# A change to a kernel

A Trainium2 kernel in raw Bass. Each change is traced through the code before it is run; then its result is given, and at the end why.

## The inputs

From the reference program:

~~~python
D_MODEL = 1024
BATCH = 1
SEQ = 1024
DEPTH = 1
HEAD_DIM = 64
NSA_HEADS = 4
NSA_KV_HEADS = 1
NSA_GROUP = NSA_HEADS // NSA_KV_HEADS
CMP_BLOCK = 32
CMP_STRIDE = 16
SEL_BLOCK = 32
SEL_TOPK = 4
WINDOW = 512
FORCE_SCORE = 1.0e4
S5_WIDTH = 256
S5_GROUP = 16
S5_GROUPS = S5_WIDTH // S5_GROUP
S5_STATE = 64
SB_HEADS = 4
D_FF = 2048
CONV_WIDTH = 3
Q_BLOCK = 128
NORM_EPS = 1e-6
NEG_INF = -1e30
N_BRANCHES = 3
NSA_Q = NSA_HEADS * HEAD_DIM
NSA_KV = NSA_KV_HEADS * HEAD_DIM
SB_WIDTH = SB_HEADS * HEAD_DIM
OFF_NSA_Q = 0
OFF_CMP = OFF_NSA_Q + NSA_Q
OFF_SEL = OFF_CMP + 2 * NSA_KV
OFF_WIN = OFF_SEL + 2 * NSA_KV
OFF_NSA_G = OFF_WIN + 2 * NSA_KV
OFF_S5 = OFF_NSA_G + NSA_HEADS * 3
OFF_SB = OFF_S5 + S5_WIDTH
OFF_MG = OFF_SB + 3 * SB_WIDTH
IN_COLS = OFF_MG + N_BRANCHES * D_MODEL
kernel_name = 'hybrid_nsa_s5_stickbreak_convffn'
~~~

The reference program's inputs, by name, type and shape:

~~~text
x: float32 [1, 1024, 1024]
norm_mix: float32 [1, 1024]
w_in: float32 [1, 1024, 4748]
nsa_q_gain: float32 [1, 64]
nsa_k_gain: float32 [1, 3, 64]
cmp_pe: float32 [1, 32, 64]
cmp_wk: float32 [1, 1, 32, 64, 64]
cmp_wv: float32 [1, 1, 32, 64, 64]
s5_a_re: float32 [1, 16, 64]
s5_a_im: float32 [1, 16, 64]
s5_log_dt: float32 [1, 16]
s5_b_re: float32 [1, 16, 64, 16]
s5_b_im: float32 [1, 16, 64, 16]
s5_c_re: float32 [1, 16, 16, 64]
s5_c_im: float32 [1, 16, 16, 64]
s5_d: float32 [1, 16, 16]
s5_w_glu: float32 [1, 256, 256]
w_br_nsa: float32 [1, 256, 1024]
w_br_s5: float32 [1, 256, 1024]
w_br_sb: float32 [1, 256, 1024]
w_out: float32 [1, 1024, 1024]
norm_ffn: float32 [1, 1024]
w_up: float32 [1, 1024, 4096]
conv_w: float32 [1, 3, 4096]
conv_b: float32 [1, 4096]
w_down: float32 [1, 2048, 1024]
~~~

## The kernel

This version passes the check below. Parts that the changes do not touch are left out, as marked.

~~~python
from contextlib import ExitStack
import concourse.bass as bass
from concourse import mybir
F32 = mybir.dt.float32
F32R = mybir.dt.float32r
BF16 = mybir.dt.bfloat16
I32 = mybir.dt.int32
ALU = mybir.AluOpType
ACT = mybir.ActivationFunctionType
AX = mybir.AxisListType
P = 128
D = 1024
L = 1024
KC = D // P
TB = L // P
HALF = 512
HD = 64
NH = 4
N_CMP = (L - 32) // 16 + 1
# ... lines 20 to 35 left out
OFF_SB, OFF_MG = 908, 1676
PANELS = [("col", OFF_S5), ("col", OFF_S5 + P)]
PANELS += [("col", OFF_SB + P * i) for i in range(4)]
PANELS += [("row", (OFF_SB + 512, 0)), ("row", (OFF_SB + 512, 1))]
P_S5MERGE = len(PANELS)
PANELS += [("merge", (1, j)) for j in range(4)]
P_NSAPROJ = len(PANELS)
PANELS += [("col", OFF_CMP), ("row", (OFF_Q, 0)), ("row", (OFF_Q, 1)),
           ("row", (OFF_SEL, 0)), ("row", (OFF_SEL, 1)), ("gates", OFF_G)]
PANELS += [("merge", (1, j)) for j in range(4, 8)]
P_SBMERGE = len(PANELS)
PANELS += [("merge", (2, j)) for j in range(8)]
P_NSAMERGE = len(PANELS)
PANELS += [("merge", (0, j)) for j in range(8)]
P_OUT = len(PANELS)
PANELS += [("out", (g, i)) for g in range(2) for i in range(4)]
NP = len(PANELS)
SLOT = 1280
def merge_panel(q):
    if q < 8:
        return P_S5MERGE + q if q < 4 else P_NSAPROJ + 6 + q - 4
    return (P_SBMERGE if q < 16 else P_NSAMERGE) + q % 8
def program(nc, x, norm_mix, w_in, nsa_q_gain, nsa_k_gain, cmp_pe, cmp_wk, cmp_wv,
            s5_a_re, s5_a_im, s5_log_dt, s5_b_re, s5_b_im, s5_c_re, s5_c_im, s5_d, s5_w_glu,
            w_br_nsa, w_br_s5, w_br_sb, w_out, norm_ffn, w_up, conv_w, conv_b, w_down, out, x2_dram):
    ctx = ExitStack()
    with ctx:
        def sb(name, shape, dt=F32, at=ctx):
            return at.enter_context(nc.sbuf_tensor(name, shape, dt))
        def sem(name):
            return ctx.enter_context(nc.semaphore(name))
        ps = ctx.enter_context(nc.psum_tensor("ps", [P, 8, HALF], F32))
        hTh = sb("hTh", [P, KC, L], F32R)
        hTl = sb("hTl", [P, KC, L], F32R)
        raw = sb("raw", [P, 2, SLOT])
        wh = sb("wh", [P, 2, SLOT], F32R)
        wl = sb("wl", [P, 2, SLOT], F32R)
        zero1 = sb("zero1", [P, 1])
        ident = sb("ident", [P, P])
# ... lines 75 to 86 left out
        gain1 = sb("gain1", [P, KC])
        gain2 = sb("gain2", [P, KC])
        qgain = sb("qgain", [P, HD])
        kgain = sb("kgain", [P, 3, HD])
        peT = sb("peT", [P, 32])
        convw = sb("convw", [P, 3, 32])
        convb = sb("convb", [P, 32])
        rowss = sb("rowss", [P, 3, TB])
        gates = sb("gates", [P, TB, 12])
        small = sb("small", [P, 512])
        mix = ExitStack()
        merged = sb("merged", [P, 8, L], at=mix)
        arena1 = sb("arena1", [P, 6144], at=mix)
        mixT = sb("mixT", [P, 2, L], at=mix)
        arena2 = sb("arena2", [P, 2048], at=mix)
# ... lines 102 to 114 left out
        xn = [arena1[:, 1024 * i:1024 * (i + 1)] for i in range(6)]
# ... lines 116 to 129 left out
        wglu = a3(2048, 512)
        base = [a3(2560, 256), a3(2816, 256)]
        btmp = [a3(3072 + 128 * i, 128) for i in range(4)]
        craw = [a3(3584, 128), a3(3712, 128)]
        braw = [a3(3840, 128), a3(3968, 128)]
        def sm(i, n=8):
            return small[:, 8 * i:8 * i + n]
        def er(k, ri):
            return small[:, 352 + 80 * ri + 8 * k:360 + 80 * ri + 8 * k]
# ... lines 139 to 148 left out
        STEPS = []
# ... lines 150 to 152 left out
        NS = len(STEPS)
        S5_ALONE = 6
        C_LAST = NS - 8
        BOTH, c = [], 0
        for e in range(S5_ALONE, 16):
            for part in (("tables", "tables2") if e % 2 == 0 else ()) + ("in", "scan", "out"):
                BOTH += [(part, e), ("sb", c)]
# ... lines 160 to 167 stand in the diff
        sq_tmp = arena1[:, 4096:6144]
        cmp_in = arena1[:, 0:32 * N_CMP].rearrange("p (l n) -> p l n", l=32)
        cmp_w = arena1[:, 2016:4064].rearrange("p (l e) -> p l e", l=32)
        q_tok = arena2[:, :].rearrange("p (t c) -> p t c", t=TB)
        kv_tok = a3(0, 2048).rearrange("p (t c) -> p t c", t=TB)
        kvcT = a3(2048, 1024)
# ... lines 174 to 182 left out
        stat = [a3(3784 + 128 * i, 128).rearrange("p (h c) -> p h c", h=NH) for i in range(2)]
        score = small[:, 164:308].rearrange("p (n c) -> p n c", n=4)
# ... lines 185 to 193 stand in the diff
                sems[name] = sem(name)
            return sems[name]
        def n_prod(kind, arg):
            if kind == "col":
                return 2
# ... lines 199 to 205 stand in the diff
        def n_elem(kind):
            return {"col": 1024, "row": 1024, "gates": 96, "merge": 1280, "out": 1024}[kind]
        prod_after, n = [], 0
        for kind, arg in PANELS:
            n += n_prod(kind, arg)
            prod_after.append(n)
# ... lines 212 to 253 left out
        for op in PLAN:
            if op[0] in ("max", "stat", "o"):
# ... lines 256 to 261 stand in the diff
            else:
# ... lines 263 to 272 stand in the diff
                dst = raw[:, p % 2, :]
                landing = S(f"w_in{p % 2}")
                if kind == "col":
                    eng.dma_start(dst[:, 0:1024].rearrange("p (k n) -> p k n", k=KC),
# ... lines 277 to 285 left out
                elif kind == "merge":
# ... lines 287 to 290 left out
                    eng.dma_start(dst[:, 1024:1280].rearrange("p (k n) -> p k n", k=2),
                                  w_mix[b][0, :, j * P:(j + 1) * P].rearrange("(k p) n -> p k n", p=P)
                                  ).then_inc(landing, 16)
                else:
                    g, i = arg
# ... lines 296 to 301 stand in the diff
                    eng.dma_start(cmp_w[HD:P], cmp_wv[0, 0].rearrange("l d e -> d l e")).then_inc(S("cmpw_in"), 16)
                if p == P_OUT + 1:
                    eng.wait_ge(S("mT_lo"), KC)
                    for hf in range(2):
                        eng.dma_start(merged[:, 4 * hf:4 * hf + 4, :],
# ... lines 307 to 315 left out
            eng.wait_ge(S("x2_part"), 16)
            for hf in range(2):
                eng.dma_start(x2_dram[hf * HALF:(hf + 1) * HALF, :].rearrange("(t p) d -> p t d", p=P),
                              merged[:, 4 * hf:4 * hf + 4, :]).then_inc(S("x2_saved"), 16)
# ... lines 320 to 346 left out
        def _(eng):
            seq = [0]
            def then(ins):
                seq[0] += 1
                ins.then_inc(S("pool_seq"), 1)
                eng.wait_ge(S("pool_seq"), seq[0])
            def select(out_, pattern, op, fill, base, mult):
                then(eng.affine_select(out=out_, in_=out_, pattern=pattern, compare_op=op, fill=fill,
                                       base=base, channel_multiplier=mult))
# ... lines 356 to 358 left out
            eng.tensor_copy(ident16[:, :], ident[:, :]).then_inc(S("ident_ready"), 1)
            then(eng.memset(row_even, 1.0))
            select(row_even, [[-32, 4]], ALU.is_ge, 0.0, 0, 1)
            eng.affine_select(out=row_even, in_=row_even, pattern=[[32, 4]], compare_op=ALU.is_ge, fill=0.0,
                              base=15, channel_multiplier=-1).then_inc(S("row_even"), 1)
            def split(p, n, s_in, v_in, s_hi, s_lo):
                eng.wait_ge(s_in, v_in)
                eng.tensor_tensor(wh[:, p, 0:n], raw[:, p, 0:n], zero1[:, 0:1].broadcast_to((P, n)),
                                  ALU.add).then_inc(s_hi[0], 1)
                eng.wait_ge(*s_hi)
                eng.tensor_tensor(wl[:, p, 0:n], raw[:, p, 0:n], wh[:, p, 0:n].bitcast(F32),
# ... lines 370 to 376 stand in the diff
            then(eng.memset(upper[:, :], -1.0))
# ... lines 378 to 403 left out
            eng.wait_ge(S("w_split"), P_NSAPROJ + 8)
# ... lines 405 to 436 left out
            for k in range(2):
                eng.wait_ge(S("prod"), prod_after[NP - 2 + k])
# ... lines 439 to 450 left out
        def _(eng):
            mm = eng.matmul
            def mm3(out_, ah, al, bh, bl, first, last):
# ... lines 454 to 472 stand in the diff
                s = p % 2
                for kc in range(KC) if part is None else (2 * part, 2 * part + 1):
                    w = slice(kc * P, (kc + 1) * P)
                    t = slice(hf * HALF, (hf + 1) * HALF)
                    ins = mm3(ps[:, bank, :], wh[:, s, w], wl[:, s, w], hTh[:, kc, t], hTl[:, kc, t],
                              kc == 0, kc == KC - 1)
                if part in (None, 3):
                    ins.then_inc(S("prod"), 1)
            def row_panels(p, bank_free):
                for i in range(2):
                    panel_ready(p + i)
                    s = (p + i) % 2
                    for b in range(4):
                        if i == 0:
                            bank_free(b)
                        for r in range(2):
                            tb = 2 * b + r
                            for k in range(4):
                                kc = 4 * i + k
# ... lines 492 to 495 left out
                        if i == 1:
                            ins.then_inc(S("prod"), 1)
                    if i == 0:
                        ins.then_inc(S("prod"), 1)
            def merge_piece(q, piece):
                p = merge_panel(q)
                s = p % 2
                b0 = 4 if q < 4 else 0
                if piece < 2:
                    panel_ready(p)
                    if q == 0:
                        eng.wait_ge(S("glu_sig"), 4)
                    else:
                        eng.wait_ge(S("th_done"), 2 * (q - 1) + piece + 1)
                    col_half(p, piece, b0 + piece)
                    return
                if q % 8 == 0:
                    eng.wait_ge(S("br_ready"), 2 * (q // 8 + 1))
                for hf in range(2):
                    if q == 0:
                        eng.wait_ge(S("glu_sig"), 4)
                    elif q == 16:
                        eng.wait_ge(S("br_read"), 32)
                        eng.wait_ge(S("on_read"), 2 * TB)
                    else:
                        eng.wait_ge(S("br_read"), 2 * (q - 1) + hf + 1)
                    for k in range(2):
                        w = slice(1024 + k * P, 1024 + (k + 1) * P)
                        t = slice(hf * HALF, (hf + 1) * HALF)
# ... lines 525 to 535 stand in the diff
                ins = eng.transpose(ps[:, 4, k * P:(k + 1) * P], bpack[k // 2][:, (k % 2) * P:(k % 2 + 1) * P],
                                    ident[:, :])
            ins.then_inc(S("s5T_ps"), 1)
            for k in range(4):
                ins = eng.transpose(ps[:, 5, k * P:(k + 1) * P], cpack[k // 2][:, (k % 2) * P:(k % 2 + 1) * P],
                                    ident[:, :])
            ins.then_inc(S("s5T_ps"), 1)
            def s5_in(e):
                i, hf = e // 2, e % 2
                m, j = i // 4, i % 4
                r = slice(32 * j, 32 * j + 32)
# ... lines 547 to 553 stand in the diff
                    ins = mm(ps[:, 4 + ri, :], bT[ri][r, m * P:(m + 1) * P],
# ... lines 555 to 567 left out
            for e in range(S5_ALONE + 1):
                s5_in(e)
                if e in (1, 2, 3, 4):
                    p = 1 + e
# ... lines 572 to 578 stand in the diff
                if e:
                    s5_out(e - 1)
            def sb_z(c):
                g, h, q, kb, c0, first, last = STEPS[c]
                r = slice(64 * (h % 2), 64 * (h % 2) + 64)
                if c == 0:
                    eng.wait_ge(S("main_free"), 16)
# ... lines 586 to 600 left out
            def sb_pv(c):
# ... lines 602 to 605 left out
                mm(ps[64 * (h % 2):64 * (h % 2) + 64, 2 + g % 2, c0:HALF], vS[:, kb, h * HD:(h + 1) * HD],
                   wt[c >= C_LAST][c % 2][:, c0:HALF], start=first, stop=last, skip_group_check=True).then_inc(S("pv_done"), 1)
# ... lines 608 to 626 left out
            eng.wait_ge(S("wglu_in"), 16)
# ... lines 628 to 639 left out
            for hf in range(2):
                eng.wait_ge(S("w_exp"), NS)
                col_half(p, hf, hf)
            def q_bank(b):
                if b < 2:
                    eng.wait_ge(S("main_free"), 17 + b)
                else:
                    eng.wait_ge(S("o_read"), 8)
# ... lines 648 to 662 stand in the diff
                for k in range(4):
                    t, c0 = 4 * (b % 2) + k, 128 * (b // 2)
                    ins = eng.transpose(ps[0:HD, 4 + b, k * P:(k + 1) * P], kv_tok[:, t, c0:c0 + HD], ident[:, :])
                ins.then_inc(S("kT_ps"), 1)
            eng.wait_ge(S("cmpw_in"), 32)
            eng.wait_ge(S("cmp_in"), 1)
            for b in range(2):
                r = slice(64 * b, 64 * b + 64)
                if b == 0:
                    eng.wait_ge(S("gates_ready"), 1)
                else:
                    eng.wait_ge(S("main_free"), 24)
# ... lines 675 to 678 left out
            eng.wait_ge(S("main_free"), 25)
            eng.transpose(ps[0:HD, 2, 0:N_CMP], kcn, ident[0:N_CMP, 0:N_CMP]
                          ).then_inc(S("kcmpT_ps"), 1)
            def fill(k):
# ... lines 683 to 707 left out
                ins.then_inc(S("prod"), 1)
# ... lines 709 to 722 left out
            for op in PLAN:
# ... lines 724 to 753 left out
                elif kind == "pvc":
# ... lines 755 to 757 left out
                    else:
                        eng.wait_ge(S("main_free"), 26)
# ... lines 760 to 846 left out
            for g in range(2):
                for i in range(4):
# ... lines 849 to 851 left out
                    for tb in range(TB):
                        if i == 0:
                            if g:
                                eng.wait_ge(S("x2_part"), tb + 1)
# ... lines 856 to 863 left out
                        for k in range(2):
                            kc = 2 * i + k
                            eng.wait_ge(S("mT_lo"), kc + 1)
                            t = slice(tb * P, (tb + 1) * P)
                            w = slice(k * HALF, (k + 1) * HALF)
                            ins = mm3(ps[:, tb, :], hTh[:, kc, t], hTl[:, kc, t], wh[:, s, w], wl[:, s, w],
                                      kc == 0, kc == KC - 1)
                        if i == 3:
                            ins.then_inc(S("prod"), 1)
# ... lines 873 to 886 stand in the diff
                            ins = mm3(ps[:, 4 * u + 2 * k + hf, :], wh[:, k, w], wl[:, k, w],
                                      hTh[:, kc, t], hTl[:, kc, t], kc == 0, kc == KC - 1)
# ... lines 889 to 916 left out
        def _(eng):
            seq = [0]
            def then(ins):
# ... lines 920 to 942 stand in the diff
                        if tb >= 6:
                            eng.wait_ge(S(tag + "ps"), 8)
                        eng.activation(xn[tb % 6], merged[:, tb, :], ACT.Square,
                                       accum_out=rowss[:, 0, tb:tb + 1]).then_inc(S(tag + "ss"), 1)
                    if tb:
# ... lines 948 to 982 stand in the diff
                eng.activation(th[:, hf * HALF:(hf + 1) * HALF], ps[:, hf + (4 if q < 4 else 0), :], ACT.Tanh, scale=0.5
                               ).then_inc(S("th_done"), 1)
            def sb_log(c):
                c0 = STEPS[c][4]
                a = zl[c >= C_LAST][c % 2][:, c0:HALF]
# ... lines 988 to 993 left out
            def sb_weight(c):
# ... lines 995 to 998 left out
                eng.activation(wt[c >= C_LAST][c % 2][:, c0:HALF], ps[:, c % 2, c0:HALF], ACT.Exp).then_inc(S("w_exp"), 1)
            for c in range(NS + 1):
# ... lines 1001 to 1006 left out
                if c == C_LAST:
# ... lines 1008 to 1012 left out
                    for k in range(4):
                        eng.wait_ge(S("glu_ps"), k + 1)
                        eng.activation(tm[k], ps[:, 4 + k, :], ACT.Sigmoid).then_inc(S("glu_sig"), 1)
                if c > C_LAST + 1:
                    for q, piece in MERGE_AT(c):
                        if piece < 2:
                            merge_gate(q, piece)
# ... lines 1020 to 1027 stand in the diff
                kind, n = op[0], op[1]
                if kind == "fill" and n % 10 in (3, 7):
                    merge_gate(4 + n // 10, n % 10 // 4)
# ... lines 1031 to 1057 left out
            for q in range(16, 24):
                for hf in range(2):
                    merge_gate(q, hf)
            eng.wait_ge(S("prod"), prod_after[P_OUT - 1])
# ... lines 1062 to 1068 stand in the diff
                    eng.wait_ge(S("act_done"), 2 * jj + (u - 1))
                eng.activation(conv[:, u, k, :], ps[:, 4 * u + 2 * k:4 * u + 2 * k + 2, :].rearrange("p a b -> p (a b)"),
                               ACT.Identity, bias=convb[:, bass.ds(j + 16 * k, 1)],
                               scale=convw[:, 2, bass.ds(j + 16 * k, 1)]).then_inc(S("tap2"), 1)
            def ffn_pair(jj, u, peeled):
# ... lines 1074 to 1078 left out
            eng.wait_ge(S("const_in"), 16 * 9)
# ... lines 1080 to 1084 left out
            for cg in range(32):
# ... lines 1086 to 1092 left out
                eng.activation(hTh[:, cg % 8, :], act[:, cg % 16, :], ACT.Copy).then_inc(S("dn_hi_x"), 1)
        @block.vector
        def _(eng):
            seq = [0]
            tt, ts, stt = eng.tensor_tensor, eng.tensor_scalar, eng.scalar_tensor_tensor
            def then(ins):
                seq[0] += 1
                ins.then_inc(S("dve_seq"), 1)
# ... lines 1101 to 1107 stand in the diff
                        ts(rowss[:, 1, tb:tb + 1], rowss[:, 0, tb:tb + 1], 1.0 / D, EPS, ALU.mult, ALU.add
                           ).then_inc(S(tag + "ms"), 1)
                    if tb:
                        t = tb - 1
                        eng.wait_ge(S(tag + "rt"), t + 1)
# ... lines 1113 to 1123 stand in the diff
                for k in range(2):
# ... lines 1125 to 1130 stand in the diff
            tt(sm(5), sm(4), sm(0), ALU.mult)
            then(tt(sm(6), sm(4), sm(1), ALU.mult))
            then(ts(sm(7), sm(6), 1.0 / TWO_PI, MAGIC, ALU.mult, ALU.add))
            ts(small[:, 217:218], small[:, 216:217], -1.0, 1.0, ALU.mult, ALU.add)
            then(ts(sm(7), sm(7), MAGIC, None, ALU.subtract))
            for part in (PI_A, PI_B, PI_C):
                then(stt(sm(6), sm(7), -part, sm(6), ALU.mult, ALU.add))
            then(ts(sm(8), sm(6), 0.5, None, ALU.mult))
# ... lines 1139 to 1145 stand in the diff
            tt(er(0, 1), sm(12), sm(13), ALU.mult)
            then(ts(sm(10), sm(14), -1.0, 1.0, ALU.mult, ALU.add))
            ts(sm(19), sm(19), -2.0, None, ALU.mult)
            ts(er(0, 1), er(0, 1), 2.0, None, ALU.mult)
# ... lines 1150 to 1178 left out
            for ri in range(2):
                for g in range(2):
                    r = slice(64 * g, 64 * g + 64)
                    ins = eng.tensor_copy(bpack[ri][r].rearrange("p (i g c) -> p i g c", g=2, c=16)[:, :, g, :],
                                          v3(btmp[2 * ri][r]))
                    for m in range(2):
                        ts(cpack[ri][:, m * P + g * 64:m * P + g * 64 + 64], craw[ri][:, m * 64:m * 64 + 64],
                           small[:, 216 + g:217 + g], None, ALU.mult)
# ... lines 1187 to 1208 stand in the diff
                t = slice(hf * HALF, (hf + 1) * HALF)
                src = ps[:, m % 4, :]
                if m < 4:
                    ins = eng.tensor_copy(uT[:, m // 2, t], src)
                elif m < 8:
                    ins = ts(qS[:, m // 2 - 2, t], src, SCALE, None, ALU.mult)
                elif m < 12:
                    ins = eng.tensor_copy(kS[:, m // 2 - 4, t], src)
                elif m < 16:
                    ins = eng.tensor_copy(vS[:, 2 * (m - 12):2 * (m - 12) + 2, :].rearrange("p a b -> p (a b)"), src)
                elif m < 18:
                    ins = eng.tensor_copy(kvcT[:, t], src)
                else:
                    b = (m - 18) % 4
# ... lines 1223 to 1230 stand in the diff
            eng.tensor_copy(cT[0], ps[:, 5, 0:256]).then_inc(S("s5T_read"), 1)
            ts(cT[1], ps[:, 5, 256:512], -1.0, None, ALU.mult).then_inc(S("s5T_read"), 1)
# ... lines 1233 to 1295 left out
            def s5_glu():
                eng.wait_ge(S("pv_done"), C_LAST)
                for k in range(4):
# ... lines 1299 to 1303 left out
                    ins = tt(br_l[:, oc, t], tm[k], br_h[:, oc, t].bitcast(F32), ALU.subtract)
                    if hf:
                        ins.then_inc(S("br_ready"), 1)
                eng.tensor_copy(mixT[:, 0, :], qS[:, 0, :])
# ... lines 1308 to 1314 stand in the diff
                    eng.wait_ge(S("th_done"), 2 * q + hf + 1)
                    eng.wait_ge(S("prod"), prod_before(p) + hf + 3)
                    dst = merged[:, q % 8, t] if q < 8 else th[:, t]
                    stt(dst, th[:, t], 1.0, ps[:, bank, :], ALU.add, ALU.mult).then_inc(S("br_read"), 1)
                    if q >= 8:
                        eng.wait_ge(S("br_read"), 2 * q + hf + 1)
                        tt(merged[:, q % 8, t], merged[:, q % 8, t], th[:, t], ALU.add
                           ).then_inc(S("merge_done"), 1)
# ... lines 1323 to 1359 left out
            def sb_o(c):
# ... lines 1361 to 1363 left out
                dst = qS if h < 3 else mixT
                eng.tensor_copy(dst[r, h // 2, q * HALF:(q + 1) * HALF], ps[r, 2 + g % 2, :]).then_inc(S("o_read"), 1)
# ... lines 1366 to 1397 left out
            for m in range(16, 26):
# ... lines 1399 to 1401 left out
                if m == 17:
                    eng.wait_ge(S("const_in"), 16 * 9)
                    eng.wait_ge(S("main_free"), 18)
# ... lines 1405 to 1408 left out
                    ins.then_inc(S("cmp_in"), 1)
# ... lines 1410 to 1413 left out
            eng.wait_ge(S("main_free"), 26)
# ... lines 1415 to 1419 left out
            ts(small[:, 0:48], small[:, 0:48], 1.0 / HD, EPS, ALU.mult, ALU.add).then_inc(S("qk_ms"), 1)
# ... lines 1421 to 1424 left out
            then(tt(kvv, kvv, over(rk, (P, TB, 2, HD)), ALU.mult))
# ... lines 1426 to 1431 stand in the diff
                eng.tensor_copy(dst[0:HD, (b % 2) * HALF:(b % 2 + 1) * HALF], ps[0:HD, 4 + b, :]
                                ).then_inc(S("kT_read"), 1)
            eng.wait_ge(S("cmp_done"), 1)
            eng.tensor_copy(kcn, ps[0:N_CMP, 0, 0:HD]).then_inc(S("cmp_read"), 1)
# ... lines 1436 to 1438 left out
            ts(small[0:N_CMP, 161:162], small[0:N_CMP, 160:161], 1.0 / HD, EPS, ALU.mult, ALU.add).then_inc(S("kc_ms"), 1)
            eng.wait_ge(S("cmp_done"), 2)
            eng.tensor_copy(vcmp[0:N_CMP, :], ps[0:N_CMP, 1, 0:HD]).then_inc(S("cmp_read"), 1)
            eng.wait_ge(S("kc_rt"), 1)
            then(eng.reciprocal(small[0:N_CMP, 163:164], small[0:N_CMP, 162:163]))
            stt(kcn, kcn, small[0:N_CMP, 163:164], kgain[0:N_CMP, 0, :], ALU.mult, ALU.mult).then_inc(S("kcmp_normed"), 1)
            eng.wait_ge(S("kcmpT_ps"), 1)
            eng.tensor_copy(kcmpT[0:HD, 0:N_CMP], ps[0:HD, 2, 0:N_CMP]).then_inc(S("kcmp_read"), 1)
            eng.wait_ge(S("nsa_consts"), 1)
            eng.wait_ge(S("gates_ready"), 1)
            def compressed(hb):
# ... lines 1450 to 1462 left out
                tt(pc3, pc3, over(cmax.unsqueeze(2), (P, 16, N_CMP)), ALU.add).then_inc(S("pc_sub"), 1)
# ... lines 1464 to 1488 left out
            def head_max(op):
# ... lines 1490 to 1493 left out
                dst = stat[n % 2][:, h, 1 + b:2 + b] if n < 4 else pmax[:, gr, h, b:b + 1]
                eng.tensor_reduce(dst, ps[:, 6, 0:w], AX.X, ALU.max, negate=True).then_inc(S("t6_read"), 1)
# ... lines 1496 to 1499 left out
            def branch_out(n, br):
                v = 2 * n + (br == "sel")
                src = ps[:, 7 if v % 2 else 3, 0:4 * 65].rearrange("p (h d) -> p h d", h=NH)
# ... lines 1503 to 1511 left out
            for op in PLAN:
# ... lines 1513 to 1524 left out
                elif kind == "pvc":
                    eng.wait_ge(S("pvc_done"), n + 1)
                    eng.wait_ge(S("kcmpT_ps"), 1)
                    tt(oacc[:, n, :].rearrange("p (h d) -> p h d", h=NH),
                       ps[:, 3, 0:256].rearrange("p (h d) -> p h d", h=NH),
                       over(gates[:, n, 0:12:3].unsqueeze(2), (P, NH, HD)), ALU.mult).then_inc(S("cmp_out"), 1)
# ... lines 1531 to 1548 left out
            eng.wait_ge(S("prod"), prod_after[P_SBMERGE + 7])
            for k in range(2):
                src = oacc.rearrange("p n (c q) -> p c n q", c=2)[:, k]
                dst = [b[:, k, :].rearrange("p (n q) -> p n q", n=TB) for b in (br_h, br_l)]
                then(eng.tensor_copy(dst[0], src))
                tt(dst[1], src, dst[0].bitcast(F32), ALU.subtract).then_inc(S("br_ready"), 1)
            for q in range(16, 24):
                merge(q)
            for j in range(KC):
                eng.wait_ge(S("mT_hi"), j + 1)
                stt(hTl[:, j, :], merged[:, j, :], 0.5, hTh[:, j, :].bitcast(F32), ALU.mult, ALU.subtract
                    ).then_inc(S("mT_lo"), 1)
            eng.wait_ge(S("x_again"), 32)
            for g in range(2):
                for tb in range(TB):
# ... lines 1564 to 1570 stand in the diff
                src = ps[:, 4 * u + 2 * k:4 * u + 2 * k + 2, :].rearrange("p a b -> p (a b)")
                eng.wait_ge(S("tap2"), 4 * jj + (2 * u + k + 1))
                stt(buf[:, 1:L], src[:, 0:L - 1], convw[:, 1, bass.ds(j + 16 * k, 1)], buf[:, 1:L],
# ... lines 1574 to 1623 left out
~~~

## The check

Each version is built for the chip and then run in the instruction-level simulator with its race detector on. The run must end, and the outputs must be finite and agree with the reference within bounds. A version can fail by a data race, a semaphore race, a deadlock, NaN or inf, wrong values, a read of memory that it has not written, or a refusal by the build. The simulator fills memory that was never written with NaN and refuses most reads of bytes that still belong to an earlier tile. The race detector takes semaphore waits and drains, with what follows from them, as order. Queue order serves between TensorE's matmuls and transposes, except in the row-tile case below; on another engine it does not order a compute instruction's write after an earlier compute instruction's read, whatever the distance. It also counts as data races, when nothing orders them, two engines on one PSUM bank and 32-partition quadrant, reads included; two matmuls from different row tiles of one tiling mode into one bank and quadrant; and two Pool instructions in which different Q7 cores both read or both write the same 16 partitions, the cores being counted from each operand's start partition. A wait on an engine's compute instruction covers its earlier compute instructions. Most reads of SBUF or PSUM bytes last written under another tensor's name are refused, padding included.

## Change 1, to the kernel above

~~~diff
--- before.py
+++ after.py
@@ -160,8 +160,8 @@
                 c += 1
         assert c == C_LAST
         def MERGE_AT(c):
-            j = 2 * (c - C_LAST - 2)
-            return [(i // 3, i % 3) for i in (j, j + 1)] if c < NS else []
+            j = c - C_LAST - 2
+            return [(j // 3, j % 3)] if c < NS else []
         qT = arena1[:, 0:4096].rearrange("p (n h q) -> p n h q", n=TB, h=NH)
         kselT = arena1[:, 4096:5120]
         kwinT = arena1[:, 5120:6144]
@@ -185,9 +185,10 @@
         repl = small[:, 308:452].rearrange("p (n c) -> p n c", n=4)
         pmax = small[:, 452:468].rearrange("p (g h b) -> p g h b", g=2, h=NH)
         cmax, csum, rden, coef = small[:, 468:484], small[:, 484:500], small[:, 500:504], small[:, 504:508]
+        gateT = merged[0:12, 6, :]
         kcn, kcsq = a3(3656, HD)[0:N_CMP], a3(3720, HD)[0:N_CMP]
         oacc = mixT[:, :, :].rearrange("p c l -> p (c l)").rearrange("p (n x) -> p n x", n=TB)
-        th_s5, th_nsa = arena2[:, 0:1024], kvcT
+        th_s5, th_nsa = merged[:, 7, :], kvcT
         sems = {}
         def S(name):
             if name not in sems:
@@ -199,7 +200,7 @@
             if kind == "row":
                 return 1 if arg[1] == 0 else 4
             if kind == "gates":
-                return 1
+                return 2
             if kind == "merge":
                 return 4
             return 8 if arg[1] == 3 else 1
@@ -256,6 +257,8 @@
                 t6[op] = len(t6)
                 t6_act[op] = op[1] if op[0] == "stat" else sum(o[0] == "stat" for o in t6_act)
                 t6_dve[op] = t6[op] - t6_act[op]
+        def n_bank(g):
+            return g if g < 8 else 4 + g % 4
         def dn_consumed(eng, d):
             if d % 8 == 7:
                 eng.wait_ge(S("y_ready"), 8 * (d // 8 + 1))
@@ -263,10 +266,35 @@
                 eng.wait_ge(S("dn_used"), d + 1 - d // 8)
         @block.sync
         def _(eng):
-            for hf in range(2):
-                eng.dma_start(merged[:, 4 * hf:4 * hf + 4, :],
-                              x[0, hf * HALF:(hf + 1) * HALF, :].rearrange("(t p) d -> p t d", p=P)
-                              ).then_inc(S(f"x_in{hf}"), 16)
+            for t in range(TB):
+                eng.dma_start(merged[:, t, :], x[0, t * P:(t + 1) * P, :]).then_inc(S(f"x_in{t}"), 16)
+            def load(dst, src, name="const_in"):
+                eng.dma_start(dst, src, allow_slow_non_contiguous=True).then_inc(S(name), 16)
+            def load_s5():
+                s5col = lambda a: a[0].rearrange("(i g) p -> (g p) i", g=2)
+                load(sm(0), s5col(s5_a_re), "s5_in")
+                load(sm(1), s5col(s5_a_im), "s5_in")
+                dt_v = s5_log_dt[0].rearrange("(i g o) -> g i o", g=2, o=1)
+                for g in range(2):
+                    load(sm(2)[64 * g:64 * g + 64].rearrange("p (i o) -> p i o", o=1),
+                         dt_v[g:g + 1].broadcast_to((64, 8, 1)), "s5_in")
+                load(sm(3, 2), s5_d[0].rearrange("(m a) c -> (a c) m", m=2), "s5_in")
+                for ri, b in enumerate((s5_b_re, s5_b_im)):
+                    load(braw[ri].rearrange("p (i c) -> p i c", c=16), b[0].rearrange("(i g) p c -> (g p) i c", g=2), "s5_in")
+                for ri, c in enumerate((s5_c_re, s5_c_im)):
+                    load(craw[ri].rearrange("p (m s) -> p m s", m=2), c[0].rearrange("(m a) c s -> (a c) m s", m=2), "s5_in")
+                load(wglu.rearrange("p (k n) -> p k n", k=2), s5_w_glu[0].rearrange("(k p) n -> p k n", p=P), "wglu_in")
+            def load_constants():
+                load(gain2[:, :], norm_ffn[0].rearrange("(c p) -> p c", p=P))
+                load(qgain[:, :], nsa_q_gain[0:1, :].broadcast_to((P, HD)))
+                load(kgain[:, :, :].rearrange("p a b -> p (a b)"),
+                     nsa_k_gain[0:1].rearrange("o a b -> o (a b)").broadcast_to((P, 3 * HD)))
+                for b in range(2):
+                    load(peT[64 * b:64 * b + 64, :], cmp_pe[0].rearrange("l d -> d l"))
+                for k in range(3):
+                    load(convw[:, k, :], conv_w[0, k].rearrange("(c p) -> p c", p=P))
+                load(convb[:, :], conv_b[0].rearrange("(c p) -> p c", p=P))
+            load(gain1[:, :], norm_mix[0].rearrange("(c p) -> p c", p=P), "gain_in")
             for p, (kind, arg) in enumerate(PANELS):
                 if p >= 2:
                     eng.wait_ge(S("w_split"), p - 1)
@@ -296,6 +324,10 @@
                     eng.dma_start(dst[:, 0:1024].rearrange("p (k n) -> p k n", k=2),
                                   w_out[0, i * 256:(i + 1) * 256, g * HALF:(g + 1) * HALF]
                                   .rearrange("(k p) n -> p k n", p=P)).then_inc(landing, 16)
+                if p == 1:
+                    load_s5()
+                if p == 3:
+                    load_constants()
                 if p == P_NSAPROJ:
                     eng.wait_ge(S("pv_done"), NS)
                     eng.dma_start(cmp_w[0:HD], cmp_wk[0, 0].rearrange("l d e -> d l e")).then_inc(S("cmpw_in"), 16)
@@ -370,7 +402,7 @@
                                   ALU.subtract).then_inc(s_lo, 1)
             def split_panel(p):
                 if p >= 2:
-                    eng.wait_ge(S("prod"), prod_after[p - 2])
+                    eng.wait_ge(S("prod"), prod_after[p - 2] + (p == 2))
                 split(p % 2, n_elem(PANELS[p][0]), S(f"w_in{p % 2}"), landed[p], (S("w_hi"), p + 1), S("w_split"))
             split_panel(0)
             split_panel(1)
@@ -454,19 +486,18 @@
                 mm(out_, ah, bh, start=first, stop=False, skip_group_check=True)
                 mm(out_, ah, bl, start=False, stop=False, skip_group_check=True)
                 return mm(out_, al, bh, start=False, stop=last, skip_group_check=True)
-            def norm_transposes(tag):
+            def norm_transposes(tag, hf):
                 eng.wait_ge(S("ident_ready"), 1)
-                for hf in range(2):
-                    for c in range(KC):
-                        g = hf * KC + c
-                        if g >= 8:
-                            eng.wait_ge(S(tag + "lo"), g - 7)
-                        for k in range(4):
-                            t = 4 * hf + k
-                            eng.wait_ge(S(tag + "xn"), t + 1)
-                            ins = eng.transpose(ps[:, g % 8, k * P:(k + 1) * P],
-                                                xn[t % 6][:, c * P:(c + 1) * P], ident[:, :])
-                        ins.then_inc(S(tag + "ps"), 1)
+                for c in range(KC):
+                    g = hf * KC + c
+                    if g >= 8:
+                        eng.wait_ge(S(tag + "lo"), g - 3)
+                    for k in range(4):
+                        t = 4 * hf + k
+                        eng.wait_ge(S(tag + "xn"), t + 1)
+                        ins = eng.transpose(ps[:, n_bank(g), k * P:(k + 1) * P],
+                                            xn[t % 6][:, c * P:(c + 1) * P], ident[:, :])
+                    ins.then_inc(S(tag + "ps"), 1)
             def panel_ready(p):
                 eng.wait_ge(S("w_split"), p + 1)
             def col_half(p, hf, bank, part=None):
@@ -525,11 +556,12 @@
                         ins = mm3(ps[:, b0 + 2 + hf, :], wh[:, s, w], wl[:, s, w], br_h[:, k, t], br_l[:, k, t],
                                   k == 0, k == 1)
                     ins.then_inc(S("prod"), 1)
-            norm_transposes("n1")
-            eng.wait_ge(S("n1lo"), 16)
-            for p in range(2):
-                panel_ready(p)
-                for hf in range(2):
+            for hf in range(2):
+                norm_transposes("n1", hf)
+                eng.wait_ge(S("n1lo"), 8 * hf + 8)
+                for p in range(2):
+                    if hf == 0:
+                        panel_ready(p)
                     col_half(p, hf, 2 * p + hf)
             eng.wait_ge(S("bpack_ready"), 1)
             for k in range(4):
@@ -547,7 +579,7 @@
                 if e == 0:
                     eng.wait_ge(S("s5T_read"), 4)
                 if j == 0:
-                    eng.wait_ge(S("main_free"), 2 * m + hf + 1)
+                    eng.wait_ge(S("main_free"), m + 2 * hf + 1)
                 if e:
                     eng.wait_ge(S("bu_read"), e)
                 for ri in range(2):
@@ -572,7 +604,7 @@
                     panel_ready(p)
                     for hf in range(2):
                         m = 2 * p + hf
-                        eng.wait_ge(S("main_free"), m - 3)
+                        eng.wait_ge(S("main_free"), max(4, m - 3))
                         col_half(p, hf, m % 4)
                 if e == 5:
                     row_panels(6, lambda b: eng.wait_ge(S("main_free"), 9 + b))
@@ -648,15 +680,21 @@
             row_panels(p + 1, q_bank)
             row_panels(p + 3, lambda b: eng.wait_ge(S("main_free"), 19 + b))
             panel_ready(p + 5)
-            eng.wait_ge(S("main_free"), 23)
-            s = (p + 5) % 2
-            for tb in range(TB):
-                t = slice(tb * P, (tb + 1) * P)
+            for hf in range(2):
+                eng.wait_ge(S("main_free"), 23 + hf)
                 for kc in range(KC):
                     w = slice(kc * 12, kc * 12 + 12)
-                    ins = mm3(ps[:, 0, tb * 12:tb * 12 + 12], hTh[:, kc, t], hTl[:, kc, t],
-                              wh[:, s, w], wl[:, s, w], kc == 0, kc == KC - 1)
-            ins.then_inc(S("prod"), 1)
+                    t = slice(hf * HALF, (hf + 1) * HALF)
+                    ins = mm3(ps[0:12, hf, :], wh[:, (p + 5) % 2, w], wl[:, (p + 5) % 2, w],
+                              hTh[:, kc, t], hTl[:, kc, t], kc == 0, kc == KC - 1)
+                ins.then_inc(S("prod"), 1)
+            for q in range(2, 4):
+                for piece in range(3):
+                    merge_piece(q, piece)
+            eng.wait_ge(S("gateT"), 2)
+            for tb in range(TB):
+                ins = eng.transpose(ps[:, 0, tb * 12:tb * 12 + 12], gateT[:, tb * P:(tb + 1) * P], ident[0:12, 0:12])
+            ins.then_inc(S("gate_ps"), 1)
             eng.wait_ge(S("k_normed"), 1)
             eng.wait_ge(S("br_read"), 8)
             for b in range(4):
@@ -873,14 +911,16 @@
                     if i < 3:
                         ins.then_inc(S("prod"), 1)
             eng.wait_ge(S("x2_part"), 16)
-            norm_transposes("n2")
-            eng.wait_ge(S("n2lo"), 16)
+            norm_transposes("n2", 0)
+            norm_transposes("n2", 1)
             def up_pair(jj, u, peeled):
                 for k in range(2):
                     eng.wait_ge(S("up_split"), 4 * jj + (2 * u + k + 1))
                     if not peeled:
                         eng.wait_ge(S("up_read"), 4 * jj + (2 * u + k - 3))
                     for hf in range(2):
+                        if peeled:
+                            eng.wait_ge(S("n2lo"), 16 if u or hf or k else 12)
                         for kc in range(KC):
                             w = slice(kc * P, (kc + 1) * P)
                             t = slice(hf * HALF, (hf + 1) * HALF)
@@ -920,23 +960,7 @@
                 seq[0] += 1
                 ins.then_inc(S("act_seq"), 1)
                 eng.wait_ge(S("act_seq"), seq[0])
-            def load(dst, src, name="const_in"):
-                eng.dma_start(dst, src, allow_slow_non_contiguous=True).then_inc(S(name), 16)
-            load(gain1[:, :], norm_mix[0].rearrange("(c p) -> p c", p=P), "gain_in")
-            s5col = lambda a: a[0].rearrange("(i g) p -> (g p) i", g=2)
-            load(sm(0), s5col(s5_a_re), "s5_in")
-            load(sm(1), s5col(s5_a_im), "s5_in")
-            dt_v = s5_log_dt[0].rearrange("(i g o) -> g i o", g=2, o=1)
-            for g in range(2):
-                load(sm(2)[64 * g:64 * g + 64].rearrange("p (i o) -> p i o", o=1),
-                     dt_v[g:g + 1].broadcast_to((64, 8, 1)), "s5_in")
-            load(sm(3, 2), s5_d[0].rearrange("(m a) c -> (a c) m", m=2), "s5_in")
-            for ri, b in enumerate((s5_b_re, s5_b_im)):
-                load(braw[ri].rearrange("p (i c) -> p i c", c=16), b[0].rearrange("(i g) p c -> (g p) i c", g=2), "s5_in")
-            for ri, c in enumerate((s5_c_re, s5_c_im)):
-                load(craw[ri].rearrange("p (m s) -> p m s", m=2), c[0].rearrange("(m a) c s -> (a c) m s", m=2), "s5_in")
-            load(wglu.rearrange("p (k n) -> p k n", k=2), s5_w_glu[0].rearrange("(k p) n -> p k n", p=P), "wglu_in")
-            def norm(tag, gain, source_ready):
+            def norm_tiles(tag, source_ready):
                 for tb in range(TB + 1):
                     if tb < TB:
                         source_ready(tb)
@@ -948,35 +972,27 @@
                         eng.wait_ge(S(tag + "ms"), tb)
                         eng.activation(rowss[:, 1, tb - 1:tb], rowss[:, 1, tb - 1:tb], ACT.Sqrt
                                        ).then_inc(S(tag + "rt"), 1)
-                for g in range(16):
-                    hf, c = g // KC, g % KC
+            def norm_high(tag, gain, hf):
+                for g in range(hf * KC, hf * KC + KC):
+                    c = g % KC
                     eng.wait_ge(S(tag + "ps"), g + 1)
-                    eng.activation(hTh[:, c, hf * HALF:(hf + 1) * HALF], ps[:, g % 8, :], ACT.Copy,
+                    eng.activation(hTh[:, c, hf * HALF:(hf + 1) * HALF], ps[:, n_bank(g), :], ACT.Copy,
                                    scale=gain[:, c:c + 1]).then_inc(S(tag + "hi"), 1)
+            norm_tiles("n1", lambda tb: eng.wait_ge(S(f"x_in{tb}"), 16))
             eng.wait_ge(S("s5_in"), 16 * 9)
             eng.activation(sm(4), sm(2), ACT.Exp).then_inc(S("s5_dt"), 1)
-            load(gain2[:, :], norm_ffn[0].rearrange("(c p) -> p c", p=P))
-            load(qgain[:, :], nsa_q_gain[0:1, :].broadcast_to((P, HD)))
-            load(kgain[:, :, :].rearrange("p a b -> p (a b)"),
-                 nsa_k_gain[0:1].rearrange("o a b -> o (a b)").broadcast_to((P, 3 * HD)))
-            for b in range(2):
-                load(peT[64 * b:64 * b + 64, :], cmp_pe[0].rearrange("l d -> d l"))
-            for k in range(3):
-                load(convw[:, k, :], conv_w[0, k].rearrange("(c p) -> p c", p=P))
-            load(convb[:, :], conv_b[0].rearrange("(c p) -> p c", p=P))
             eng.wait_ge(S("gain_in"), 16)
-            norm("n1", gain1, lambda tb: eng.wait_ge(S(f"x_in{tb // 4}"), 16))
+            norm_high("n1", gain1, 0)
             eng.wait_ge(S("s5_angles"), 1)
             eng.activation(sm(12), sm(8), ACT.Sin)
             eng.activation(sm(13), sm(9), ACT.Sin).then_inc(S("s5_sin"), 1)
             eng.activation(sm(14), sm(5), ACT.Tanh, scale=0.5).then_inc(S("s5_tanh"), 1)
+            norm_high("n1", gain1, 1)
             def merge_gate(q, hf):
                 p = merge_panel(q)
-                th = th_s5 if q < 4 else th_nsa
+                th = th_s5 if q < 7 else th_nsa
                 eng.wait_ge(S("prod"), prod_before(p) + hf + 1)
-                if q == 4:
-                    eng.wait_ge(S("cmp_in"), 1)
-                elif 1 <= q <= 8:
+                if 1 <= q <= 8:
                     eng.wait_ge(S("br_read"), 2 * (q - 1) + hf + 1)
                 elif q > 8:
                     eng.wait_ge(S("merge_done"), 2 * (q - 9) + hf + 1)
@@ -1020,8 +1036,12 @@
             eng.wait_ge(S("qk_ms"), 1)
             eng.activation(small[:, 48:96], small[:, 0:48], ACT.Sqrt).then_inc(S("qk_rt"), 1)
             eng.wait_ge(S("prod"), prod_after[P_NSAPROJ + 5])
-            eng.activation(gates[:, :, :].rearrange("p a b -> p (a b)"), ps[:, 0, 0:96], ACT.Sigmoid
-                           ).then_inc(S("gates_ready"), 1)
+            for hf in range(2):
+                eng.activation(gateT[:, hf * HALF:(hf + 1) * HALF], ps[0:12, hf, :], ACT.Sigmoid
+                               ).then_inc(S("gateT"), 1)
+            for q in range(2, 4):
+                for hf in range(2):
+                    merge_gate(q, hf)
             eng.wait_ge(S("kc_ms"), 1)
             eng.activation(small[0:N_CMP, 162:163], small[0:N_CMP, 161:162], ACT.Sqrt).then_inc(S("kc_rt"), 1)
             for op in PLAN:
@@ -1062,7 +1082,9 @@
             for j in range(KC):
                 eng.wait_ge(S("merge_done"), 16 + 2 * j + 2)
                 eng.activation(hTh[:, j, :], merged[:, j, :], ACT.Copy, scale=0.5).then_inc(S("mT_hi"), 1)
-            norm("n2", gain2, lambda tb: eng.wait_ge(S("x2_part"), TB + tb + 1))
+            norm_tiles("n2", lambda tb: eng.wait_ge(S("x2_part"), TB + tb + 1))
+            norm_high("n2", gain2, 0)
+            norm_high("n2", gain2, 1)
             def conv_first(j, jj, u, k, peeled):
                 eng.wait_ge(S("up_done"), 4 * jj + (2 * u + k + 1))
                 if not peeled:
@@ -1101,7 +1123,7 @@
                 eng.wait_ge(S("dve_seq"), seq[0])
             def over(ap, shape):
                 return ap.broadcast_to(shape)
-            def norm(tag, gain, peeled_wait=None):
+            def norm_tiles(tag):
                 for tb in range(TB + 1):
                     if tb < TB:
                         eng.wait_ge(S(tag + "ss"), tb + 1)
@@ -1113,11 +1135,12 @@
                         then(eng.reciprocal(rowss[:, 2, t:t + 1], rowss[:, 1, t:t + 1]))
                         ts(xn[t % 6], merged[:, t, :], rowss[:, 2, t:t + 1], None, ALU.mult
                            ).then_inc(S(tag + "xn"), 1)
-                for g in range(16):
-                    hf, c = g // KC, g % KC
+            def norm_low(tag, gain, hf):
+                for g in range(hf * KC, hf * KC + KC):
+                    c = g % KC
                     t = slice(hf * HALF, (hf + 1) * HALF)
                     eng.wait_ge(S(tag + "hi"), g + 1)
-                    stt(hTl[:, c, t], ps[:, g % 8, :], gain[:, c:c + 1], hTh[:, c, t].bitcast(F32),
+                    stt(hTl[:, c, t], ps[:, n_bank(g), :], gain[:, c:c + 1], hTh[:, c, t].bitcast(F32),
                         ALU.mult, ALU.subtract).then_inc(S(tag + "lo"), 1)
             def split_mixT(after):
                 eng.wait_ge(S("prod"), after)
@@ -1125,6 +1148,7 @@
                     then(eng.tensor_copy(br_h[:, k, :], mixT[:, k, :]))
                     tt(br_l[:, k, :], mixT[:, k, :], br_h[:, k, :].bitcast(F32), ALU.subtract
                        ).then_inc(S("br_ready"), 1)
+            norm_tiles("n1")
             eng.wait_ge(S("s5_dt"), 1)
             eng.wait_ge(S("row_even"), 1)
             eng.tensor_reduce(small[:, 216:217], row_even, AX.X, ALU.add)
@@ -1139,7 +1163,7 @@
             then(ts(sm(10), sm(8), -1.0, None, ALU.mult))
             then(tt(sm(10), sm(10), sm(8), ALU.min))
             ts(sm(9), sm(10), TWO_PI / 4, None, ALU.add).then_inc(S("s5_angles"), 1)
-            norm("n1", gain1)
+            norm_low("n1", gain1, 0)
             eng.wait_ge(S("s5_sin"), 1)
             eng.wait_ge(S("s5_tanh"), 1)
             tt(sm(19), sm(12), sm(12), ALU.mult)
@@ -1187,22 +1211,6 @@
             eng.memset(base[0][:, :].rearrange("p (i t) -> p i t", t=32)[:, :, 0:1], 1.0)
             eng.memset(base[1][:, :].rearrange("p (i t) -> p i t", t=32)[:, :, 0:1], 0.0).then_inc(S("bpack_ready"), 1)
             eng.wait_ge(S("bpack_ready"), 1)
-            for k in range(9):
-                tt(sm(25), er(k, 1), er(k, 1), ALU.mult)
-                then(tt(sm(26), er(k, 0), er(k, 0), ALU.mult))
-                tt(er(k + 1, 0), sm(26), sm(25), ALU.subtract)
-                then(stt(er(k + 1, 1), er(k, 0), 2.0, er(k, 1), ALU.mult, ALU.mult))
-            b3 = [b.rearrange("p (i t) -> p i t", t=32) for b in base]
-            for k in range(5):
-                n = 2 ** k
-                c = [over(er(k, ri).unsqueeze(2), (P, 8, n)) for ri in range(2)]
-                t3 = [btmp[i][:, 0:8 * n].rearrange("p (i t) -> p i t", t=n) for i in range(4)]
-                tt(t3[0], b3[0][:, :, 0:n], c[0], ALU.mult)
-                tt(t3[1], b3[1][:, :, 0:n], c[1], ALU.mult)
-                tt(t3[2], b3[0][:, :, 0:n], c[1], ALU.mult)
-                then(tt(t3[3], b3[1][:, :, 0:n], c[0], ALU.mult))
-                tt(b3[0][:, :, n:2 * n], t3[0], t3[1], ALU.subtract)
-                then(tt(b3[1][:, :, n:2 * n], t3[2], t3[3], ALU.add))
             def evac(m, value):
                 eng.wait_ge(S("prod"), value)
                 hf = m % 2
@@ -1223,8 +1231,27 @@
                     dst = q_tok if m < 22 else kv_tok
                     ins = eng.tensor_copy(dst[:, 2 * b:2 * b + 2, :].rearrange("p a b -> p (a b)"), ps[:, b, :])
                 ins.then_inc(S("main_free"), 1)
-            for m in range(4):
-                evac(m, m + 1)
+            norm_low("n1", gain1, 1)
+            evac(0, 1)
+            evac(2, 2)
+            for k in range(9):
+                tt(sm(25), er(k, 1), er(k, 1), ALU.mult)
+                then(tt(sm(26), er(k, 0), er(k, 0), ALU.mult))
+                tt(er(k + 1, 0), sm(26), sm(25), ALU.subtract)
+                then(stt(er(k + 1, 1), er(k, 0), 2.0, er(k, 1), ALU.mult, ALU.mult))
+            b3 = [b.rearrange("p (i t) -> p i t", t=32) for b in base]
+            for k in range(5):
+                n = 2 ** k
+                c = [over(er(k, ri).unsqueeze(2), (P, 8, n)) for ri in range(2)]
+                t3 = [btmp[i][:, 0:8 * n].rearrange("p (i t) -> p i t", t=n) for i in range(4)]
+                tt(t3[0], b3[0][:, :, 0:n], c[0], ALU.mult)
+                tt(t3[1], b3[1][:, :, 0:n], c[1], ALU.mult)
+                tt(t3[2], b3[0][:, :, 0:n], c[1], ALU.mult)
+                then(tt(t3[3], b3[1][:, :, 0:n], c[0], ALU.mult))
+                tt(b3[0][:, :, n:2 * n], t3[0], t3[1], ALU.subtract)
+                then(tt(b3[1][:, :, n:2 * n], t3[2], t3[3], ALU.add))
+            evac(1, 3)
+            evac(3, 4)
             eng.wait_ge(S("s5T_ps"), 2)
             eng.tensor_copy(bT[0], ps[:, 4, 0:256]).then_inc(S("s5T_read"), 1)
             eng.tensor_copy(bT[1], ps[:, 4, 256:512]).then_inc(S("s5T_read"), 1)
@@ -1308,7 +1335,7 @@
                 then(eng.tensor_copy(mixT[0:64, 1, :], qS[0:64, 1, :]))
             def merge(q, halves=(0, 1)):
                 p = merge_panel(q)
-                th = th_s5 if q < 4 else th_nsa
+                th = th_s5 if q < 7 else th_nsa
                 for hf in halves:
                     t = slice(hf * HALF, (hf + 1) * HALF)
                     bank = 2 if 4 <= q < 16 else 6 + hf if q < 4 else 2 + hf
@@ -1426,6 +1453,10 @@
             tt(kvv, kvv, over(kgain[:, 1:3, :].unsqueeze(1), (P, TB, 2, HD)), ALU.mult).then_inc(S("k_normed"), 1)
             then(tt(qv, qv, over(small[:, 96:128].unsqueeze(2), (P, 32, HD)), ALU.mult))
             tt(qv, qv, over(qgain[:, :].unsqueeze(1), (P, 32, HD)), ALU.mult).then_inc(S("q_normed"), 1)
+            for q in range(2, 4):
+                merge(q)
+            eng.wait_ge(S("gate_ps"), 1)
+            eng.tensor_copy(gates[:, :, :].rearrange("p a b -> p (a b)"), ps[:, 0, 0:96]).then_inc(S("gates_ready"), 1)
             for b in range(4):
                 eng.wait_ge(S("kT_ps"), b + 1)
                 dst = kselT if b < 2 else kwinT
@@ -1564,7 +1595,9 @@
                     eng.wait_ge(S("prod"), prod_before(P_OUT + 4 * g + 3) + tb + 1)
                     a = merged[:, tb, g * HALF:(g + 1) * HALF]
                     tt(a, a, ps[:, tb, :], ALU.add).then_inc(S("x2_part"), 1)
-            norm("n2", gain2)
+            norm_tiles("n2")
+            norm_low("n2", gain2, 0)
+            norm_low("n2", gain2, 1)
             def taps(jj, u, k):
                 j = 2 * jj + u
                 buf = conv[:, u, k, :]
~~~

### Trace

1. The hunks, in diff order.
 - `MERGE_AT`: one merge piece per step instead of two.
 - `gateT = merged[0:12, 6, :]` is new; `th_s5` moves to `merged[:, 7, :]`.
 - `n_prod("gates")` goes from 1 to 2; `n_bank` is new.
 - Sync queue: eight x loads on `x_in0..7`; the constant loads move here from ScalarE, `gain1` before the panels, the others after panels 1 and 3.
 - `split_panel`: wait raised by one for p == 2.
 - `norm_transposes` by half, with `n_bank` and `g - 3`; the first two projection panels interleaved by half; `s5_in` and `main_free` waits adapted.
 - Gates: PE writes banks 0 and 1, 12 partitions; merge pieces q = 2, 3 come next; then transposes into bank 0.
 - n2: `n2lo` wait moved into `up_pair`.
 - ScalarE and VectorE: norm split into tiles, high and low; `merge_gate` and `merge` use `q < 7`; gates sigmoid into `gateT`; q = 2, 3 merged later; VectorE copies `gates`.

2. Banks of the norm. For g = 0..7 the bank is g. For g = 8..15 it is 4..7, used twice. At g = 8, `eng.wait_ge(S(tag + "lo"), g - 3)` is lo >= 5, so g = 4, the last user of bank 4, has been read. At g = 12 it is lo >= 9, so g = 8 has been read; at g = 15 it is lo >= 12, so g = 11 (bank 7). VectorE's low read waits on `hi` of the same g, so ScalarE's read is covered too. Closed.

3. Does the half-by-half start hang? PE half 0 needs xn 1..4 and no lo. ScalarE at tb = 6 needs ps >= 8, which is all of half 0, so xn slots 0 and 1 are free for t = 6, 7. VectorE runs `norm_tiles`, raises `s5_angles`, then runs `norm_low(…, 0)`. ScalarE runs `norm_high` 0 and then waits for `s5_angles`, which VectorE raises before its own `norm_low(…, 0)`. PE then waits for lo >= 8 and computes banks 0 and 2. No cycle.

4. Projection order. prod 1 is panel 0 half 0 (m = 0, bank 0), prod 2 is panel 1 half 0 (m = 2, bank 2), prod 3 is m = 1, prod 4 is m = 3. `evac(0, 1)`, `evac(2, 2)`, `evac(1, 3)`, `evac(3, 4)` match. In `s5_in`, `m + 2 * hf + 1` gives 1, 2 for half 0 and 3, 4 for half 1, the same order. `max(4, m - 3)` covers banks 0..3 for panels 2 and 3. Is slot 0 of `wh` overwritten early? Panel 0 finishes at prod 3, and `prod_after[0] + (p == 2)` = 2 + 1 = 3. Closed.

5. Moved loads. s5_in counts a_re, a_im, dt twice, d, b twice, c twice: 9, as the wait `16 * 9` wants. const_in counts gain2, qgain, kgain, peT twice, convw three times, convb: 9. At panel 3 the sync queue waits only for w_split >= 2. Closed. Whether any scratch of the S5 setup aliases `xn` rests on lines 116 to 129, left out.

6. `MERGE_AT`. C_LAST = NS - 8, and the callers use c > C_LAST + 1, so c runs from NS - 6 to NS - 1 and j from 0 to 5. The pieces are (0,0), (0,1), (0,2), (1,0), (1,1), (1,2). Only q = 0 and 1 are merged here. In the old text, i ran 0..11 and covered q = 0..3.

7. Question: does the panel stream follow that move? The panel list is not in the diff. Panels 0..5 are col, 6 and 7 row, so `P_S5MERGE` = 8. Panels 8..11 are the merge panels of q = 0..3, by `return P_S5MERGE + q if q < 4`. `P_NSAPROJ` = 12: 12 is col, 13 and 14 row, 15 and 16 row, 17 gates, and 18..21 are q = 4..7.
 The prod totals are: 12 after panel 5, 13 after 6, 17 after 7, then 21, 25, 29, 33 after panels 8, 9, 10, 11.

8. PE order after the change. Pieces of q = 0 and 1 use panels 8 and 9, bringing prod to 25. Next come `col_half(p, hf, hf)` and `row_panels(p + 1, q_bank)`, `row_panels(p + 3, …)`, `panel_ready(p + 5)`, and only after the gates `for q in range(2, 4): for piece in range(3): merge_piece(q, piece)`. The definition of p is in lines left out, but ScalarE's gates wait, `prod_after[P_NSAPROJ + 5]`, and the gates kind at that index fix p = 12. So panels 12..17 are consumed before 10 and 11.

9. The producer side. `split_panel(p)` waits for `prod_after[p - 2] + (p == 2)`:
 - p = 10 needs prod >= 21, met;
 - p = 11 needs prod >= 25, met after q = 1;
 - p = 12 needs prod >= prod_after[10] = 29.
 The four counts from 25 to 29 were to come from panel 10, that is, from q = 2. That is now issued on PE after panels 12..17. PE needs panel 12 split first: `panel_ready(12)` is `w_split >= 13`. Pool holds w_split at 12 and PE holds prod at 25.

10. Does the unseen guard in lines 628 to 639 matter? Suppose panel 12's `panel_ready` were absent there: two prods from `col_half` would give 27, still under 29. The visible `row_panels(13, …)` calls `panel_ready(p + i)`, which is w_split >= 14. Panel 12's split still waits for 29, and panel 13's waits for 33. The stop remains.

11. Could another order of splitting in Pool's left-out loop rescue it? w_split is a count and `split` waits on `(S("w_hi"), p + 1)`, which ties the count to p, so panel 13 cannot be announced before 12. The sync queue also loads in `enumerate(PANELS)` order, with `w_split >= p - 1` before slot p % 2 is refilled: panel 13 is not loaded before w_split is 12, and panel 14 needs 13. Nothing else raises prod in this stretch: the increments are PE's own matmuls, in PE's program order. The cycle is PE -> w_split -> Pool -> prod -> PE.

12. The same mismatch appears on ScalarE. It waits for `prod_after[P_NSAPROJ + 5]` before writing `gateT`, and that total includes the 8 prods of panels 10 and 11. PE would have raised only the total less 8 at that point, and q = 2 piece 0 needs `th_done` >= 3, while ScalarE runs `merge_gate(2, …)` only after `gateT`. This would be a second cycle even with weights available.

13. The remaining places. `gateT` sits in column 6 of `merged`; the x tile was read long before, and `merge(6)` follows VectorE's wait on `gate_ps`. `th_s5` in column 7 is last read by `merge(6)`; q = 7 uses `kvcT`, and its gate waits for br_read >= 13, later on VectorE than cmp_in. In `up_pair`, n2lo >= 12 suffices for half 0 in bank 0, since all of half 0 is split at 8; every other group waits for 16.

14. Weighing. The early norm and projection changes close. The certain fault is that q = 2 and 3 are consumed after panels 12..17 while the panel list and its cumulative prod counts still place them before. PE stops at the first NSA projection panel with prod = 25, and Pool waits for 29. This holds on every schedule, and no printed line before it fails. The forecast is a hang.

Verdict before the run: it deadlocks (chance of passing: 3 in 100).

### Result

The version deadlocked.

~~~text
DeadlockException: Deadlock detected!
simulate(): machine quiescent with 11 timeline(s) still parked — deadlock:
  Core 0: PE waits for PL, PL waits for PE.
  The program has branches, so an instruction said to be still to come may never run.
  Core 0: PE is stuck at I-2063 (EventSemaphore, just before kernel.py:486): w_split (Sem113) is 12 and must be >= 13. PL I-422 (TensorTensor, kernel.py:401) would add 1, but comes 2 instructions after I-419, where PL is stuck; 33 more instructions would add to it.
  Core 0: PL is stuck at I-419 (EventSemaphore, just before kernel.py:398): prod (Sem136) is 25 and must be >= 29. PE I-2087 (Matmult, kernel.py:488) would add 1, but comes 24 instructions after I-2063, where PE is stuck; 123 more instructions would add to it.
  Core 0: ACT is stuck at I-7922 (Activation, kernel.py:1037): qk_ms (Sem218) is 0 and must be >= 1. DVE I-10106 (TensorScalarPtr, kernel.py:1447) would add 1, but comes 17 instructions after I-10074, where DVE is stuck.
  Core 0: DVE is stuck at I-10074 (TensorCopy
~~~

## Trying a fix

Steps 8 and 9 found it: PE stands at `w_split` 12, needing 13; Pool stands at `prod` 25, needing 29. The message is cut inside DVE's line. `PANELS` and `merge_panel` must follow PE's new order: q = 2, 3 after gates. That also cures step 12's count.

~~~diff
--- before.py
+++ after.py
@@ -39,9 +39,9 @@
 PANELS += [("row", (OFF_SB + 512, 0)), ("row", (OFF_SB + 512, 1))]
 P_S5MERGE = len(PANELS)
-PANELS += [("merge", (1, j)) for j in range(4)]
+PANELS += [("merge", (1, j)) for j in range(2)]
 P_NSAPROJ = len(PANELS)
 PANELS += [("col", OFF_CMP), ("row", (OFF_Q, 0)), ("row", (OFF_Q, 1)),
            ("row", (OFF_SEL, 0)), ("row", (OFF_SEL, 1)), ("gates", OFF_G)]
-PANELS += [("merge", (1, j)) for j in range(4, 8)]
+PANELS += [("merge", (1, j)) for j in range(2, 8)]
 P_SBMERGE = len(PANELS)
 PANELS += [("merge", (2, j)) for j in range(8)]
@@ -54,5 +54,5 @@
 def merge_panel(q):
     if q < 8:
-        return P_S5MERGE + q if q < 4 else P_NSAPROJ + 6 + q - 4
+        return P_S5MERGE + q if q < 2 else P_NSAPROJ + 6 + q - 2
     return (P_SBMERGE if q < 16 else P_NSAMERGE) + q % 8
 def program(nc, x, norm_mix, w_in, nsa_q_gain, nsa_k_gain, cmp_pe, cmp_wk, cmp_wv,
~~~

`P_NSAPROJ` becomes 10, so its split needs `prod` >= 21 and the next one 25, both reached. Gates are panel 15 and q = 2, 3 are panels 16, 17; parity and `P_SBMERGE` = 22 stay. Pool's `P_NSAPROJ + 8` still follows the gates. The risk is a left-out line with fixed panel numbers, or a race on `cmp_w`, whose load now passes fewer split waits, or in the gate path, which has not yet run. A pass is likelier than not. Chance of passing: 80 in 100.

The patched version passed the check.

The pass confirms that the list now matches PE's order: the repair cures the fault, adds no wait and gives up no part of the change. The race feared on `cmp_w`, and a fault in the gate path, did not show under the race detector. The run covers all of change 1 together with the patch, so no single hunk is proven alone, and the patched version was not run on a chip. The printed lines show no other place to mend.

## Why change 1 failed

The rule comes from the code: `prod_after` sums counts in list order, and `split_panel(p)` waits on the sum for `p - 2`, so PE must be able to raise the counts of every panel up to `p - 2` before it needs panel `p`. Two neighbouring panels may still be interleaved where the count allows for it, as panels 0 and 1 are with `(p == 2)`. Before the change, `MERGE_AT` issued q = 0 to 3 ahead of the NSA panels, which matched their place in the list.

A chip would hang too, since these are the kernel's own waits; the Trainium skill's page on debugging hangs names unsatisfiable semaphore waits as a cause.

The trace in hindsight. The forecast of the trace was right, and by the true cause: steps 7 to 9 decided it.

Step 12 is false in its blocker, "q = 2 piece 0 needs `th_done` >= 3, while ScalarE runs `merge_gate(2, …)` only after `gateT`". The gates of q = 0 and 1 already raise `th_done` to 4, so that wait is met; q = 3 piece 0, needing 5, would block. The second cycle still stands in the failing version: ScalarE wants 47, and PE's counts before q = 3 come to only 43. It is absent from the patched version, whose total there is 39, all raised before q = 2.

Step 5 left S5 aliasing to unseen lines, and no race showed there in the passing run. Steps 10 and 11 reasoned around other left-out lines; the deadlock settles the doubt about a rescue by Pool's loop.

To carry over. When a change moves work to another place in a consumer's program, check that the list which drives loads, splits and cumulative semaphore counts is reordered, or its counts adjusted, so that each wait can be met in the consumer's new program order.
